# A change to a kernel

A Trainium2 kernel in raw Bass. Each change is traced through the code before it is run; then its result is given, and at the end why.

## The inputs

From the reference program:

~~~python
D_MODEL = 1024
BATCH = 1
SEQ = 256
DEPTH = 2
NORM_EPS = 1e-6
GLA_HEADS = 4
GLA_DV = D_MODEL // 8
GLA_DK = GLA_DV // 2
GLA_LOWRANK = 16
GLA_TAU = 16.0
GLA_CHUNK = 64
NSA_HEADS = 8
NSA_KV_GROUPS = 2
NSA_HEAD_DIM = D_MODEL // 16
CMP_BLOCK = 32
CMP_STRIDE = 16
CMP_HIDDEN = 4 * NSA_HEAD_DIM
SEL_BLOCK = 64
N_SELECT = 8
WINDOW = 512
Q_BLOCK = 128
D_INNER = 2 * D_MODEL
SSM_HEAD_DIM = 64
SSM_HEADS = D_INNER // SSM_HEAD_DIM
SSM_GROUPS = 4
SSM_STATE = 128
CONV_K = 4
SSM_CHUNK = 64
CONV_CH = D_INNER + 2 * SSM_GROUPS * SSM_STATE
FFN_DENSE = ((8 * D_MODEL // 3 + 127) // 128) * 128
N_EXPERTS = 8
TOP_K = 2
FFN_EXPERT = 7 * D_MODEL // 2
N_EVEN = (DEPTH + 1) // 2
N_ODD = DEPTH // 2
HYB_SPLITS = (GLA_HEADS * GLA_DK, GLA_HEADS * GLA_DK, GLA_HEADS * GLA_DV, GLA_LOWRANK, GLA_HEADS * GLA_DV,
              NSA_HEADS * NSA_HEAD_DIM, 6 * NSA_KV_GROUPS * NSA_HEAD_DIM, 3 * NSA_HEADS)
HYB_IN = sum(HYB_SPLITS)
SSM_SPLITS = (D_INNER, CONV_CH, SSM_HEADS)
def setup_inputs(seed=0):
    out = dict(first_inputs(seed))
    for name, value in second_inputs(seed + 1).items():
        if name != "x":
            out[name + "_2"] = value
    return out
def setup_inputs(seed=0):
    import zlib
    import numpy as np
    out = dict(_drawn_inputs(seed))
    spreads = {}
    factors = {'gla_gk_bias': 5.545,
     'nsa_cmp_pe': 5.256,
     'dense_mod_b': 2.887,
     'ssm_conv_b': 4.995,
     'ssm_d': 3.194,
     'moe_mod_b': 2.681,
     'gdn_norm_g_2': 8.0,
     'ffn_conv_b_2': 8.0}
    for name, (base, spread) in spreads.items():
        noise = np.random.default_rng([zlib.crc32(name.encode()), seed]).standard_normal(out[name].shape)
        drawn = base * np.exp(spread * noise) if base else spread * noise
        out[name] = __import__('jax').numpy.asarray(drawn.astype(out[name].dtype))
    for name, factor in factors.items():
        out[name] = (out[name] * factor).astype(out[name].dtype)
    return out
~~~

## The kernel

This version passes the check below. Parts that the changes do not touch are left out, as marked.

~~~python
import numpy as np
import concourse.bass as bass
from concourse import mybir
from concourse.alu_op_type import AluOpType as ALU
from contextlib import ExitStack, contextmanager
F32 = mybir.dt.float32
R32 = mybir.dt.float32r
AF = mybir.ActivationFunctionType
AX = mybir.AxisListType
D = 1024
T = 256
KC = 8
SLOT = 528 * 8
NSLOT = 3
# ... lines 15 to 65 left out
    c["place"] = np.concatenate([np.tile(np.arange(NE) * CAP, (128, 2)), NOWHERE + p[:, None] + np.array([[0, 128]]), p[:, None] % 32 == np.arange(NE)[None, :]], 1)
# ... lines 67 to 72 left out
        self.value, self.place, self.left = {}, {}, {}
class Signal:
    def __init__(self, book, sem, name, by=1):
        self.book, self.sem, self.name, self.by, self.n = book, sem, name, by, 0
    def up(self, event=None):
        self.n += self.by
        if event is not None:
            self.book.value[self.name, event] = self.n
        return self.sem, self.by
    def mark(self, event):
        self.book.value[self.name, event] = self.n
    def at(self, event):
        if self.book.counting:
            return self.sem, self.book.value.get((self.name, event), 1)
        return self.sem, self.book.value[self.name, event]
    def now(self):
        return self.sem, self.n
class Done:
    def then_inc(self, *sem):
        return self
DONE = Done()
NOTHING = (None, 0)
class Engine:
    def __init__(self, e):
        self.e, self.passed = e, {}
    def wait_ge(self, sem, n):
        if n > self.passed.get(sem, 0):
            self.passed[sem] = n
            if self.e:
                self.e.wait_ge(sem, n)
    def matmul(self, o, lhsT, rhs, start=True, stop=True, skip=False):
        return self.e.matmul(o, lhsT, rhs, start=start, stop=stop, skip_group_check=skip) if self.e else DONE
    def transpose(self, o, i, ident):
        n = i.shape[0]
        return self.e.transpose(o, i, ident[0:n, 0:n]) if self.e else DONE
    def activation(self, o, i, f, **kw):
        return self.e.activation(o, i, f, **kw) if self.e else DONE
    def table(self):
        return self.e.preload_act_table_set("natural_log_exp_and_others") if self.e else DONE
    def tensor_tensor(self, o, a, b, op):
        return self.e.tensor_tensor(o, a, b, op) if self.e else DONE
    def tensor_scalar(self, o, a, s1, op0, s2=None, op1=None):
        if not self.e:
            return DONE
        return self.e.tensor_scalar(o, a, s1, None, op0) if op1 is None else self.e.tensor_scalar(o, a, s1, s2, op0, op1)
    def scalar_tensor_tensor(self, o, a, s, b, op0, op1):
        return self.e.scalar_tensor_tensor(o, a, s, b, op0, op1) if self.e else DONE
    def product_sum(self, o, a, b, total):
        return self.e.scalar_tensor_tensor(o, a, 1.0, b, ALU.mult, ALU.mult, accum_out=total) if self.e else DONE
# ... lines 122 to 124 left out
        return self.e.tensor_reduce(o, i, AX.X, op, negate=negate) if self.e else DONE
# ... lines 126 to 135 left out
    def dma_start(self, o, i):
        return self.e.dma_start(o, i) if self.e else DONE
# ... lines 138 to 159 left out
    def __init__(self, i, t, was, signal=None, landed=NOTHING):
        self.i, self.t, self.was, self.landing, self.landed = i, t, was, signal, landed
class Ring:
# ... lines 163 to 166 left out
        self.now = [None] * len(self.tensors)
        self.next = 0
    def take(self, key, i=None):
        if i is None:
            i, self.next = self.next, (self.next + 1) % len(self.tensors)
        was = self.book.left.get((self.name, self.now[i]), NOTHING)
        assert self.book.counting or self.now[i] is None or was is not NOTHING, (self.now[i], key)
        self.now[i] = key
        self.book.place[self.name, key] = i
        return Place(i, self.tensors[i], was, self.landings[i] if self.landings else None)
    def of(self, key):
        i = self.book.place.get((self.name, key), 0) if self.book.counting else self.book.place[self.name, key]
        landed = self.landings[i].at(key) if self.landings else NOTHING
        return Place(i, self.tensors[i], NOTHING, None, landed)
    def leave(self, key, signal):
        self.book.left[self.name, key] = signal.now()
# ... lines 183 to 188 left out
    def take(self, key):
        i = self.numbers[self.k % len(self.numbers)]
        self.k += 1
        return self.ring.take(key, i)
# ... lines 193 to 207 left out
def run(gen):
    for _ in gen:
# ... lines 210 to 216 stand in the diff
        a, b = self.of
        v = slot[:, 0:a * b].rearrange("p (a b) -> p a b", b=b)
        v = v[:, self.ks, self.cs]
        return v.rearrange("p a (g b) -> p a g b", g=2) if self.apart else v
# ... lines 221 to 223 left out
def row_units(key, width, c0, per, last=True):
    return [Unit(key, (KC, width), slice(k, k + per), slice(c0, c0 + 512), last and k + per == KC) for k in range(0, KC, per)]
# ... lines 226 to 237 left out
class Units:
    def __init__(self, S, name, units, size, stack=None, slots=None, buffers=None, depth=NUNIT):
# ... lines 240 to 242 left out
        self.S, self.name, self.units = S, name, list(units)
        self.slots = slots or c.slots
# ... lines 245 to 256 left out
    def whole(self, buf, n):
        u = self.units[n]
        b = 2 * u.apart or u.b
        return buf[:, n % self.depth, 0:u.a * b].rearrange("p (a b) -> p a b", b=b)
    def place(self, u):
        return u.home() if u.home else self.slots.of(u.key)
# ... lines 263 to 269 stand in the diff
    def low_signal(self, n):
        return self.S.g if n in self.on_gpsimd else self.S.v
    def split_lo(self, e, n):
        u, S = self.units[n], self.S
        s = self.place(u)
        e.wait_ge(*S.a.at((self.name, "hi", n)))
        e.tensor_tensor(self.view(self.lo, n), u.raw(s.t), self.view(self.hi, n).bitcast(F32), ALU.subtract).then_inc(*self.low_signal(n).up((self.name, "lo", n)))
        if u.last and not u.home:
            self.slots.leave(u.key, self.low_signal(n))
    def parts(self, e, n):
        e.wait_ge(*self.low_signal(n).at((self.name, "lo", n)))
        return self.whole(self.hi, n), self.whole(self.lo, n)
    def used(self, n):
        self.S.t.mark((self.name, "used", n))
    def columns(self, e, n, hT, hTl, o, c0=0, w=128, ready=None, idle=0):
        hi, lo = self.parts(e, n)
        idle_products(self.S.c, e, o[:, 0:128], idle)
        for k in range(KC):
            if ready:
                e.wait_ge(*ready(k))
            x, y = hi[:, k, c0:c0 + w], lo[:, k, c0:c0 + w]
            e.matmul(o, x, hT[:, k, :], k == 0, False)
            e.matmul(o, x, hTl[:, k, :], False, False)
            m = e.matmul(o, y, hT[:, k, :], False, k == KC - 1)
        return m
    def rows(self, e, n, hT, hTl, o, h):
        hi, lo = self.parts(e, n)
        ks = self.units[n].ks
# ... lines 298 to 321 left out
class Kit:
    def __init__(self, nc, io, cn, out):
        self.nc, self.io, self.cn, self.out = nc, io, cn, out
# ... lines 325 to 328 left out
        psum = [self.ctx.enter_context(nc.psum_tensor(f"ps{i}", [128, 512], F32)) for i in range(8)]
        self.psum = self.ring("psum", psum)
        self.banks = self.pool(range(8))
        slots = self.sb("slots", [128, NSLOT, SLOT])
        self.slot = [slots[:, i, :] for i in range(NSLOT)]
        self.slots = self.ring("slots", self.slot, "weights")
        self.K = {}
        self.X = self.sb("X", [128, 2, D])
        self.xnr = self.put(0, "xnr", [128, KC, T], R32)
        self.xn = self.sb("xn", [128, 2, D])
# ... lines 339 to 346 left out
    def put(self, at, name, shape, dt=F32):
        with self.above(at) as stack:
            return self.sb(name, shape, stack, dt)
    def event_signal(self, name, by=1):
        s = Signal(self.book, self.ctx.enter_context(self.nc.semaphore(name)), name, by)
        self.signals.append(s)
        return s
    def ring(self, name, tensors, landing=None):
# ... lines 355 to 362 left out
        self.K[name] = self.sb("k_" + (as_ or name), [128, self.cn[name].shape[1]], stack)
# ... lines 364 to 373 left out
    def load(self, e, key, src, of, pieces=None, slots=None):
        s = (slots or self.slots).take(key)
        e.wait_ge(*s.was)
        a, b = of
        v = s.t[:, 0:a * b].rearrange("p (a b) -> p a b", b=b)
        for o, i in pieces(v) if pieces else [(v, src)]:
            e.dma_start(o, i).then_inc(*s.landing.up(key))
    def columns(self, e, key, w, c0, n, slots=None):
        self.load(e, key, w[:, c0:c0 + n].rearrange("(k p) n -> p k n", p=128), (KC, n), slots=slots)
    def whole(self, e, key, w, slots=None):
# ... lines 384 to 386 left out
    def rows(self, e, key, w, r0, n, slots=None):
# ... lines 388 to 398 left out
def norm_vector(c, e, S, h):
    e.wait_ge(*S.a.at(("rst", h)))
    e.tensor_scalar(c.xn[:, h, :], c.X[:, h, :], c.rst[:, h:h + 1], ALU.mult).then_inc(*S.v.up(("xn", h)))
def idle_products(c, e, o, n):
    for _ in range(n):
        e.matmul(o, c.K["ident"][:, 0:o.shape[0]], c.K["ident"][:, :])
def turn_tensor(c, e, S, src, ready, idle=(0, 0)):
    e.wait_ge(*c.ident_landed.at("ident"))
    for n in range(4):
        h, k0 = n // 2, n % 2 * 4
        ps = c.banks.take((S.name, "turned", n))
        e.wait_ge(*ps.was)
        if n % 2 == 0:
            idle_products(c, e, ps.t[:, 0:128], idle[n // 2])
        e.wait_ge(*ready[n * len(ready) // 4])
        for k in range(4):
            m = e.transpose(ps.t[:, k * 128:(k + 1) * 128], src[:, h, (k0 + k) * 128:(k0 + k + 1) * 128], c.K["ident"])
        m.then_inc(*S.t.up(("turned", n)))
# ... lines 417 to 425 left out
def modulated_vector(c, e, S, name, hT, hTl, h):
    s1, s2 = c.s12[name]
    e.wait_ge(*columns_ready(c, name))
    e.wait_ge(*S.t.at(("turned", 2 * h)))
    for j in (4 * h, 4 * h + 1):
        n, i0, k, hs, x = modulated_piece(c, j)
        ps = c.psum.of((S.name, "turned", n))
        for i in range(2):
            e.tensor_scalar(x[:, i, :], ps.t[:, (i0 + i) * 128:(i0 + i + 1) * 128], s1[:, k + i:k + i + 1], ALU.mult, s2[:, k + i:k + i + 1], ALU.add).then_inc(*S.v.up(("modulated", j)))
    c.psum.leave((S.name, "turned", 2 * h), S.v)
def modulated_low(c, e, S, hT, hTl, h):
    for j in range(4 * h, 4 * h + 4):
        _, _, k, hs, x = modulated_piece(c, j)
        e.wait_ge(*S.a.at(("HT", j)))
        e.tensor_tensor(hTl[:, k:k + 2, hs], x, hT[:, k:k + 2, hs].bitcast(F32), ALU.subtract).then_inc(*S.v.up(("HT", j)))
def modulated_scalar(c, e, S, name, hT, h, own_first=False):
    s1, s2 = c.s12[name]
    e.wait_ge(*columns_ready(c, name))
    def high(j):
        n, i0, k, hs, x = modulated_piece(c, j)
        e.wait_ge(*(S.v if n % 2 == 0 else S.a).at(("modulated", j)))
        e.activation(hT[:, k:k + 2, hs], x, AF.Copy).then_inc(*S.a.up(("HT", j)))
    for j in (4 * h + 2, 4 * h + 3):
        if not own_first:
            high(j - 2)
        n, i0, k, hs, x = modulated_piece(c, j)
        ps = c.psum.of((S.name, "turned", n))
        e.wait_ge(*S.t.at(("turned", n)))
        for i in range(2):
            e.activation(x[:, i, :], ps.t[:, (i0 + i) * 128:(i0 + i + 1) * 128], AF.Identity, scale=s1[:, k + i:k + i + 1], bias=s2[:, k + i:k + i + 1]).then_inc(*S.a.up(("modulated", j)))
    c.psum.leave((S.name, "turned", 2 * h + 1), S.a)
    for j in range(4 * h if own_first else 4 * h + 2, 4 * h + 4):
        high(j)
# ... lines 459 to 461 left out
        ps = c.psum.of((S.name, "turned", n))
# ... lines 463 to 468 left out
        ps = c.psum.of((S.name, "turned", n))
        e.wait_ge(*S.a.at(("HT", n)))
        e.tensor_tensor(hTl[:, k0:k0 + 4, hs], ps.t[:, :].rearrange("p (a t) -> p a t", t=128), hT[:, k0:k0 + 4, hs].bitcast(F32), ALU.subtract).then_inc(*S.v.up(("HT", n)))
        c.psum.leave((S.name, "turned", n), S.v)
def project_tensor(c, e, S, U, hi, lo, first, tiles, ready, banks=None, begin=None, after=None):
# ... lines 474 to 518 left out
def project_quarters(c, e, S, U, hi, lo, first, tiles, ready, banks=None, begin=None, after=None, hold=2):
# ... lines 520 to 563 left out
def gated_vector(c, e, S, U, name, then):
# ... lines 565 to 567 left out
    e.wait_ge(*S.t.at(("turned", 3)))
    for h in range(2):
        for i in range(2):
            cs = slice(i * 512, (i + 1) * 512)
            ps = c.psum.of((S.name, U.name, "sum", h, i))
            if h and i:
                norm_vector(c, e, then, 0)
            e.wait_ge(*S.t.at((U.name, "sum", h, i)))
            e.tensor_tensor(c.xn[:, h, cs], ps.t[:, :], g[:, cs], ALU.mult).then_inc(*S.v.up())
            c.psum.leave((S.name, U.name, "sum", h, i), S.v)
# ... lines 578 to 583 stand in the diff
    for n in ("causal", "tie", "iota", "before", "ident"):
        c.const(n)
    ones = c.ones = c.sb("ones", [128, 128])
    parts = {
# ... lines 588 to 601 left out
    vec = c.vec = {}
    cols, count = {}, {}
    for block, ps in parts.items():
        count[block] = sum(s.shape[0] for _, s in ps)
        cols[block] = c.sb("v_" + block, [128, count[block]])
        at = 0
# ... lines 608 to 610 left out
    now, later = ("c", "a", "m"), ("b", "g0", "f0", "h0", "g1", "f1", "h1", "ln")
    sc, sc_e, gcol = c.sb("sc", [128, KC]), c.sb("sc_e", [128, KC]), c.sb("gcol", [128, KC])
    c.ssq, c.rst, c.eps = c.sb("ssq", [128, 2]), c.sb("rst", [128, 2]), c.sb("eps", [128, 1])
    gates = c.gates = [c.put(4 * i, f"gate{i}", [128, D]) for i in range(3)]
    s12 = c.s12 = {}
    for i, n in enumerate(("hyb", "dense", "ssm", "moe")):
        s12[n] = [c.put(12 + i / 16 + j / 32, f"s{j + 1}_{n}", [128, KC]) for j in range(2)]
    for l in range(2):
        for i in (1, 2):
            s12[f"ln{i}{l}"] = [vec[f"ln{i}_{n}{l}"] for n in ("g", "b")]
    scrow = c.put(12.5, "scrow", [128, D])
    beside = c.put(16.5, "beside", [128, 2, D])
    p3 = c.put(66.5, "p3", [128, 4, D])
# ... lines 624 to 645 stand in the diff
        at = 0
        for _, s in parts[b]:
            e.dma_start(rows[b][at:at + s.shape[0], :], s).then_inc(*rows_landed[b].up("rows"))
            at += s.shape[0]
    def scalar(e):
# ... lines 651 to 653 left out
        e.activation(sc_e[:, :], vec["c"], AF.Exp, scale=-1.0).then_inc(*S.a.up("exp"))
        rows_of(e, "a")
        for i in range(2):
            ps = c.psum.of(("scrow", i))
# ... lines 658 to 664 stand in the diff
        n = count[b]
        e.wait_ge(*ps.was)
        e.wait_ge(*ident_landed.at("ident"))
        e.wait_ge(*rows_landed[b].at("rows"))
        e.transpose(ps.t[:, 0:n], rows[b][0:n, :], K["ident"]).then_inc(*S.t.up(("cols", b)))
    def turned(e, b):
        ps = c.psum.of(("cols", b))
        e.wait_ge(*S.t.at(("cols", b)))
        e.tensor_copy(cols[b][:, :], ps.t[:, 0:count[b]]).then_inc(*S.v.up(("cols", b)))
        c.psum.leave(("cols", b), S.v)
    def spread(e, sig, name, ready, cols, pool):
        for i in range(2):
            ps = pool.take((*name, i))
            e.wait_ge(*ps.was)
            e.wait_ge(*ident_landed.at("ident"))
# ... lines 680 to 683 left out
            m.then_inc(*sig.up((*name, i)))
    def column_done(e, sig, name, part):
        s1, s2 = s12[name]
        s_ = s1 if part else s2
        e.wait_ge(*sig.now())
        e.wait_ge(*S.v.at(("cols", "m")))
        e.tensor_tensor(s_[:, :], s_[:, :], vec[name + "_mod_b"][:, part * 8:part * 8 + 8], ALU.add).then_inc(*sig.up(("mod", name, part)))
        if part:
            e.wait_ge(*sig.now())
            e.scalar_tensor_tensor(s1[:, :], s1[:, :], 1.0, vec[name + "_norm"], ALU.add, ALU.mult).then_inc(*sig.up(("mod", name, "cols")))
    def tensor(e):
        turn(e, "c", c.banks)
# ... lines 696 to 702 stand in the diff
        e.tensor_scalar(sc_e[:, :], sc_e[:, :], 1.0, ALU.add).then_inc(*S.v.up())
        e.wait_ge(*S.v.now())
        e.reciprocal(sc_e[:, :], sc_e[:, :]).then_inc(*S.v.up())
# ... lines 706 to 730 stand in the diff
        e.memset(ones[:, :], 1.0).then_inc(*S.g.up("ones"))
        e.memset(c.eps[:, :], EPS).then_inc(*S.g.up("eps"))
    def jobs():
        for name, slot, third, which in SIDE:
            chunks = [(p, k) for p in which for k in range(KC)]
            yield name, slot, [beside[:, 0, :], beside[:, 1, :], gates[third][:, :]], chunks
    def side_gpsimd(e, me):
        free = [S.t.at(("cols", now[-1])), NOTHING, NOTHING]
        for name, slot, bufs, chunks in jobs():
# ... lines 740 to 742 left out
            def get(n):
                part, k = chunks[n]
                e.wait_ge(*free[n % 3])
                e.dma_start(bufs[n % 3], w[part, k * 128:(k + 1) * 128, :]).then_inc(*beside_landed[n % 3].up((name, n)))
# ... lines 747 to 762 left out
    def side_vector(e, me):
        spread_before = NOTHING
        for name, slot, bufs, chunks in jobs():
            s1, s2 = s12[name]
            yield
            yield
            for n, (part, k) in enumerate(chunks):
                yield
                e.wait_ge(*S.a.at("scrow"))
# ... lines 772 to 774 left out
                e.product_sum(bufs[n % 3], bufs[n % 3], scrow[:, :], (s2, s1, gcol)[part][:, k:k + 1]).then_inc(*side.v.up((name, n)))
# ... lines 776 to 782 left out
                e.tensor_tensor(gcol[:, :], gcol[:, :], vec[name + "_mod_b"][:, 16:24], ALU.add).then_inc(*side.v.up(("gcol", name)))
                yield
                yield
                if name == "hyb":
                    e.wait_ge(*S.t.at(("cols", later[-1])))
# ... lines 788 to 794 left out
    def side_tensor(e, me):
        for name, slot, bufs, chunks in jobs():
            yield
            yield
            for n, (part, k) in enumerate(chunks):
# ... lines 800 to 802 left out
                if part < 2:
                    me.done.add((name, ("cols", part)))
                    continue
                yield
# ... lines 807 to 812 stand in the diff
    S.sync, S.tensor, S.vector, S.scalar, S.gpsimd = sync, tensor, vector, scalar, gpsimd
    return S
def hybrid(c):
    io, K, X, xn, vec, ones = c.io, c.K, c.X, c.xn, c.vec, c.ones
    F = c.first
    S = c.hyb = Stage(c, "hyb")
    v, a, t, g = S.v, S.a, S.t, S.g
    W = io["hyb_w_in"][0]
# ... lines 821 to 845 left out
    ph.close()
# ... lines 847 to 853 stand in the diff
    units[-1].last, units[-3].last = True, False
# ... lines 855 to 865 left out
    U = Units(S, "in", units, 1024, pg)
# ... lines 867 to 880 left out
    bk1, bk2, bs = c.pool(range(3)), c.pool([4, 3]), c.pool([3])
# ... lines 882 to 896 stand in the diff
        c.columns(e, "hyb_kv", W, 2320, 256)
        c.columns(e, "hyb_kw", W, 2576, 280)
        for j in range(2):
            c.load(e, ("hyb_w1", j), io["nsa_cmp_w1"][0][j].rearrange("(i p) n -> p i n", p=128), (16, 256))
        for r in (0, 4):
            c.rows(e, ("hyb_out", r), io["hyb_w_out"][0], r * 128, 4)
    def gpsimd(e):
        e.wait_ge(*F.v.at("early"))
# ... lines 905 to 915 left out
        e.wait_ge(*gla_landed.at("consts"))
# ... lines 917 to 933 stand in the diff
            return
# ... lines 935 to 941 stand in the diff
            ps = bk2.take(("hyb_pe", j))
            e.wait_ge(*ps.was)
# ... lines 944 to 950 stand in the diff
                what, dst, f = ("r", rs, AF.Silu) if n < QK else ("v", va, AF.Copy)
                ps = c.psum.of(("hyb", what, h))
                e.wait_ge(*t.at((what, h)))
                e.activation(dst[:, h, :], ps.t[:, :], f).then_inc(*a.up((what, h)))
                c.psum.leave(("hyb", what, h), a)
            return
        ps = c.psum.of(("hyb_tile", n))
        x = ps.t[:, 0:256]
        if QK <= n < QK + 2:
            e.wait_ge(*t.at(("tile", n)))
            e.activation(q2[:, n - QK, :], x, AF.Copy, scale=0.125).then_inc(*a.up(("q2", n - QK)))
        elif Q <= n < C:
            e.wait_ge(*t.at(("tile", n)))
            e.activation(qT[:, n - Q, :], x, AF.Copy, scale=0.125).then_inc(*a.up(("qT", n - Q)))
        elif n in (KV0, KV1):
            j = 0 if n == KV0 else 1
            e.wait_ge(*t.at(("tile", n)))
            e.activation(kb[j][:, :], x, AF.Copy).then_inc(*a.up(("kb", j)))
        elif n in (KV0 + 1, KV1 + 1):
# ... lines 970 to 973 left out
            e.activation(vT[j][:, :], x, AF.Copy).then_inc(*a.up(("vT", j)))
        elif n == GT:
            e.wait_ge(*t.at(("tile", n)))
            e.activation(vT[1][0:24, :], ps.t[0:24, 0:256], AF.Exp, scale=-1.0).then_inc(*a.up("gt"))
        else:
            return
# ... lines 980 to 986 stand in the diff
            c.psum.leave(("hyb_tile", n), v)
        elif QK + 2 <= n < V:
            e.wait_ge(*t.at(("tile", n)))
            e.tensor_copy(k2[:, n - QK - 2, :], ps.t[:, 0:256]).then_inc(*v.up(("k2", n - QK - 2)))
            c.psum.leave(("hyb_tile", n), v)
# ... lines 992 to 998 left out
            c.psum.leave(("hyb_tile", n), v)
# ... lines 1000 to 1157 left out
        ps = bk1.take(("hyb_vb", j))
# ... lines 1159 to 1164 left out
        ps = c.psum.of(("hyb_vb", j))
# ... lines 1166 to 1169 left out
        ps = bk1.take("hyb_gt")
# ... lines 1171 to 1176 left out
        ps = c.psum.of("hyb_gt")
# ... lines 1178 to 1194 left out
        ps = bk2.take(("nsa_hx", j))
# ... lines 1196 to 1203 left out
        ps = c.psum.of(("nsa_hx", j))
# ... lines 1205 to 1209 left out
        ps = bk2.take("nsa_hid")
# ... lines 1211 to 1217 left out
        ps = c.psum.of("nsa_hid")
# ... lines 1219 to 1245 left out
        ps = bk2.take("nsa_kcT")
# ... lines 1247 to 1253 left out
        ps = bk2.take("nsa_vct")
# ... lines 1255 to 1260 left out
        ps = c.psum.of("nsa_kcT")
# ... lines 1262 to 1264 left out
        ps = c.psum.of("nsa_vct")
# ... lines 1266 to 1269 left out
        ps = [bk2.take(("nsa_Sc", gi)) for gi in range(2)]
# ... lines 1271 to 1314 left out
        ps = bk2.take("nsa_pc")
# ... lines 1316 to 1321 left out
        ps = c.psum.of("nsa_pc")
# ... lines 1323 to 1381 left out
        ps = bkb[br].take(("nsa_p", br, hf, hd))
# ... lines 1383 to 1390 left out
        ps = c.psum.of(("nsa_p", br, hf, hd))
# ... lines 1392 to 1397 left out
        ps = bkb[br].take(("nsa_o", br, hf))
# ... lines 1399 to 1415 left out
        ps = c.psum.of(("nsa_o", br, hf))
# ... lines 1417 to 1554 left out
    def mix_scalar(e, ks):
        for k in ks:
            ps = c.psum.of(("hyb_mT", k))
            e.wait_ge(*t.at(("mT", k)))
            e.activation(mh[:, k, :], ps.t[:, 0:256], AF.Copy).then_inc(*a.up(("mh", k)))
    def mix_vector(e, ks):
        for k in ks:
            ps = c.psum.of(("hyb_mT", k))
            e.wait_ge(*a.at(("mh", k)))
            e.tensor_tensor(ml[:, k, :], ps.t[:, 0:256], mh[:, k, :].bitcast(F32), ALU.subtract).then_inc(*v.up(("ml", k)))
# ... lines 1565 to 1568 left out
    def tensor(e):
# ... lines 1570 to 1578 left out
        project_quarters(c, e, S, O, mh, ml, 0, [[k] for k in range(8)], lambda k: v.at(("ml", k)), [[5, 6], [7, 2]], None, out_after)
        c.side_banks = c.banks
        c.side_t.until(("hyb", "rows"))
# ... lines 1582 to 1591 stand in the diff
            beside_scalar(e, n - AHEAD - 1)
            tile_scalar(e, n - AHEAD)
# ... lines 1594 to 1598 left out
        O.split_hi(e, 3)
        O.split_hi(e, 4)
        mix_scalar(e, range(4, 8))
        for n in range(5, 8):
# ... lines 1603 to 1614 stand in the diff
            if 4 <= n < 12:
                c.vectors_vector(e, n - 4)
# ... lines 1617 to 1645 left out
    S.sync, S.tensor, S.vector, S.scalar, S.gpsimd = sync, tensor, vector, scalar, gpsimd
# ... lines 1647 to 1668 left out
def dense(c):
    io, X, xn = c.io, c.X, c.xn
    before = c.hyb
    S = c.dense = Stage(c, "dense")
    v, a, t, g = S.v, S.a, S.t, S.g
    hT, hTl_ = c.put(24.5, "HT1", [128, KC, T], R32), c.put(32.5, "HTl1", [128, KC, T], R32)
    sg = [c.put(40.5 + i, f"sg{i}", [128, T]) for i in range(2)]
    hTh, hTl = c.put(42.5, "hTh", [128, 22, T], R32), c.put(64.5, "hTl", [128, 22, T], R32)
    units = pair_units("dense", FF)
    NU = len(units)
    U = Units(S, "w", units + down_units("dense", 22), 2048, buffers=[c.put(at, f"u{n}_dense_w", [128, 3, 2048], R32) for n, at in (("h", 86.5), ("l", 110.5))])
# ... lines 1680 to 1689 left out
        turn_tensor(c, e, S, xn, [v.at(("xn", 0)), v.at(("xn", 1))], (6, 5))
# ... lines 1691 to 1696 left out
                U.columns(e, n, hT, hTl_, ps.t[:, 0:256], f * 128, ready=lambda k: v.at(("HT", 4 + k // 2)), idle=0 if n or f else 6).then_inc(*t.up(("tile", n, f)))
            U.used(n)
        project_tensor(c, e, S, U, hTh, hTl, NU, [[2 * k, 2 * k + 1] for k in range(11)], lambda k: v.at(("hTl", k)))
# ... lines 1700 to 1706 left out
        e.tensor_tensor(hTl[:, i, :], sg[i % 2][:, :], hTh[:, i, :].bitcast(F32), ALU.subtract).then_inc(*v.up(("hTl", i)))
# ... lines 1708 to 1778 left out
def mamba(c):
    io, K, X, xn, vec, ones, gates = c.io, c.K, c.X, c.xn, c.vec, c.ones, c.gates
# ... lines 1781 to 1783 left out
    W = io["ssm_w_in"][0]
# ... lines 1785 to 1799 left out
    unit_of = {m: n for n, m in enumerate(tiles)}
    Y_AT = (16, 19, 22, 25, 28, 32, 36, 39)
    AT = {}
    def place(n, *what):
        AT.setdefault(n, []).append(what)
# ... lines 1805 to 1830 left out
    xT, xt = c.put(42.5, "xT", [128, 16, T]), c.put(58.5, "xt", [128, 16, 2, 128])
# ... lines 1832 to 1847 left out
    landed = c.event_signal("ssm_consts_landed", 16)
# ... lines 1849 to 2019 left out
    def part_vector(e, what, i):
# ... lines 2021 to 2083 left out
    def parts(part, e, n):
        for what in AT.get(n, ()):
            part(e, what[0], what[1] if len(what) > 1 else None)
# ... lines 2087 to 2143 left out
def experts(c):
    io, K, X, xn, ones, gates = c.io, c.K, c.X, c.xn, c.ones, c.gates
# ... lines 2146 to 2148 left out
    HT = c.put(98.5, "HT3", [128, KC, T])
# ... lines 2150 to 2177 left out
    s1, s2 = c.s12["moe"]
# ... lines 2179 to 2197 left out
    def at(n):
        return n // PER, n % PER
# ... lines 2200 to 2702 left out
def layer(c, l):
    io, K, X, xn, ones, vec = c.io, c.K, c.X, c.xn, c.ones, c.vec
    before = c.again if l == 0 else c.layer0
    S, F = Stage(c, f"layer{l}"), Stage(c, f"layer{l}_ffn")
# ... lines 2707 to 2717 left out
    def at(kb, name, shape, dt=F32):
        return c.put(B + kb, f"{name}{l}", shape, dt)
# ... lines 2720 to 2733 left out
    qr, qk = at(80, "qr", [128, 8, T]), at(88, "qk", [128, 12, T])
# ... lines 2735 to 2753 left out
    unit_of = {m: n for n, m in enumerate(tiles)}
# ... lines 2755 to 2766 left out
    def place(n, *what):
        AT.setdefault(n, []).append(what)
# ... lines 2769 to 2784 left out
    place(7, "first_level")
# ... lines 2786 to 2798 stand in the diff
    place(13, "square", 1)
# ... lines 2800 to 2831 left out
    place(28, "attended", 1)
# ... lines 2833 to 2838 stand in the diff
    columns_landed, tables_landed, rows_landed, S.rows2_landed = [c.event_signal(f"{n}{l}_landed", 16) for n in ("columns", "tables", "norm1_rows", "norm2_rows")]
# ... lines 2840 to 2853 left out
    def gpsimd(e):
# ... lines 2855 to 2868 left out
        for i, n in enumerate(("gdn_dt_bias_2", "gdn_a_log_2")):
            e.dma_start(hcol[0:4, i:i + 1], io[n][l].rearrange("(p a) -> p a", a=1)).then_inc(*columns_landed.up("columns"))
# ... lines 2871 to 2881 left out
        for i in range(22):
# ... lines 2883 to 2885 left out
            if i == 8:
                e.wait_ge(*v.at(("X", "rows", 1)))
# ... lines 2888 to 2892 left out
    def parts(part, e, n):
        for what in AT.get(n, ()):
            part(e, *what)
    def tile_tensor(e, n):
# ... lines 2897 to 2902 left out
        elif what == "ab":
            ps = bx.take(key("ab"))
            e.wait_ge(*ps.was)
            U.columns(e, n, hT, hTl, ps.t[0:36, 0:256], 0, 36, lambda k: v.at(("HT", 4 + k // 2 if l else 2 + k // 4)), 5).then_inc(*t.up("ab"))
# ... lines 2907 to 3170 left out
    def part_vector(e, what, *i):
# ... lines 3172 to 3501 left out
    def ffn_place_free(e, n):
# ... lines 3503 to 3505 left out
        if n == 2:
            e.wait_ge(*v.at(("gdn", 1)))
            e.wait_ge(*g.at(("C", 6, 1)))
    def scalar(e):
# ... lines 3510 to 3535 left out
        for n in range(FFN_EARLY, len(FU) + AHEAD):
# ... lines 3537 to 3539 left out
            if 0 <= m < NF and m % 2:
                for f in range(2):
                    i = m - 1 + f
                    for what, x, k, r in (("cg", cg, m - 1, i), ("cu", cu, m, 22 + i)):
# ... lines 3544 to 3547 left out
                        e.activation(x[i % 3][:, :], ps.t[:, 0:256], AF.Identity, scale=w2_[:, r:r + 1], bias=wb[:, r:r + 1]).then_inc(*a.up((what, i)))
# ... lines 3549 to 3563 left out
    def vector(e):
# ... lines 3565 to 3567 left out
            turned_vector(c, e, S, hT, hTl)
# ... lines 3569 to 3579 stand in the diff
        mix_vector(e, range(4, 8))
        for n in range(5, 8):
            O.split_lo(e, n)
        normed_vector(e, "X", O, F, f"ln1{l}", hF, hFl)
# ... lines 3584 to 3620 left out
def program(nc, io, cn, out):
# ... lines 3622 to 3625 left out
    def sync(e):
        for s in stages:
            s.sync(e)
        for h in range(2):
            e.wait_ge(*last.v.at((last.x_event, h)))
            e.dma_start(out[0][h * 128:(h + 1) * 128, :], c.X[:, h, :]).then_inc(*x_out.up("out"))
# ... lines 3632 to 3667 left out
NAMES = ['x', 'c', 'hyb_norm', 'hyb_mod_w', 'hyb_mod_b', 'hyb_w_in', 'gla_gk_up', 'gla_gk_bias', 'gla_out_norm', 'nsa_cmp_pe',
# ... lines 3669 to 3671 left out
         'w_in_2', 'gdn_conv_w_2', 'gdn_a_log_2', 'gdn_dt_bias_2', 'gdn_norm_g_2', 'w_out_2', 'ln1_g_2', 'ln1_b_2', 'w_up_2',
         'ffn_conv_w_2', 'ffn_conv_b_2', 'w_down_2', 'ln2_g_2', 'ln2_b_2']
def laid_out(name, a):
    if name in ("hyb_mod_w", "dense_mod_w", "ssm_mod_w", "moe_mod_w"):
        a = a.reshape(1, D, 3, D).transpose(0, 2, 3, 1)
    elif name == "moe_w_gu":
        a = a.reshape(NE, KC, 128, 14, 512).transpose(0, 3, 2, 1, 4).reshape(1, NE, 14, 128, KC * 512)
    elif name == "moe_w_down":
        a = a.reshape(NE, 7, 4, 128, D).transpose(0, 1, 3, 2, 4).reshape(1, NE, 7, 128, 4 * D)
    return np.ascontiguousarray(a)
def kernel(**inputs):
# ... lines 3683 to 3686 left out
    for n in NAMES:
        a = laid_out(n, np.asarray(inputs[n]))
        arrays["in_" + n] = a
        io[n] = nc.dram_tensor("in_" + n, a.shape, mybir.dt.float32, kind="ExternalInput").ap()
# ... lines 3691 to 3697 left out
~~~

## The check

Each version is built for the chip and then run in the instruction-level simulator with its race detector on. The run must end, and the outputs must be finite and agree with the reference within bounds. A version can fail by a data race, a semaphore race, a deadlock, NaN or inf, wrong values, a read of memory that it has not written, or a refusal by the build. The simulator fills memory that was never written with NaN and refuses most reads of bytes that still belong to an earlier tile.

## Change 1, to the kernel above

~~~diff
--- before.py
+++ after.py
@@ -210,7 +210,7 @@
         pass
 class Unit:
     def __init__(self, key, of, ks, cs, last, home=None, apart=0):
-        self.apart = apart
+        self.apart, self.landed = apart, None
         self.key, self.of, self.ks, self.cs, self.last, self.home = key, of, ks, cs, last, home
         self.a, self.b = ks.stop - ks.start, cs.stop - cs.start
     def raw(self, slot):
@@ -263,7 +263,7 @@
     def split_hi(self, e, n):
         u, S = self.units[n], self.S
         s = self.place(u)
-        e.wait_ge(*s.landed)
+        e.wait_ge(*(u.landed() if u.landed else s.landed))
         if n >= self.depth:
             e.wait_ge(*S.t.at((self.name, "used", n - self.depth)))
         e.activation(self.view(self.hi, n), u.raw(s.t), AF.Copy).then_inc(*S.a.up((self.name, "hi", n)))
@@ -578,6 +578,7 @@
             e.wait_ge(*S.v.now())
             e.tensor_tensor(c.X[:, h, cs], c.X[:, h, cs], c.xn[:, h, cs], ALU.add).then_inc(*S.v.up(("X", h)))
     S.v.mark("gated")
+HYB_TURNED = ((0, 1), (2, 4), (3, 5), (6, 7))
 def first(c):
     io, K, X, xn = c.io, c.K, c.X, c.xn
     S = c.first = Stage(c, "first")
@@ -624,22 +625,28 @@
     rows = {b: beside[:, 0, i * 128:(i + 1) * 128] for i, b in enumerate(now)}
     rows.update({b: gates[0][:, i * 128:(i + 1) * 128] for i, b in enumerate(later)})
     ident_landed, x_landed = c.event_signal("ident_landed", 16), c.event_signal("x_landed", 16)
-    const_landed, p3_landed = c.event_signal("const_landed", 16), [c.event_signal(f"p3{i}_landed", 16) for i in range(3)]
+    const_landed, p3_landed = c.event_signal("const_landed", 16), [c.event_signal(f"p3{i}_landed", 16) for i in range(4)]
+    scale_landed = [c.event_signal(f"mod{i}_landed", 16) for i in range(6)]
     rows_landed = {b: c.event_signal(f"rows_{b}_landed", 16) for b in parts}
     c.ident_landed, c.x_landed, c.const_landed = ident_landed, x_landed, const_landed
     side = c.side = Stage(c, "side")
     beside_landed = [c.event_signal(f"beside{i}_landed", 16) for i in range(3)]
     W = io["hyb_mod_w"][0]
     src = lambda part, k, n: W[part, k * 128:(k + n) * 128, :].rearrange("(a p) n -> p a n", p=128)
-    LATE = ((0, 2), (2, 1), (3, 1))
     def sync(e):
         e.dma_start(K["ident"][:, :], c.cn["ident"]).then_inc(*ident_landed.up("ident"))
-        c.load(e, ("hyb_mod", 0), src(0, 0, 4), (4, D))
-        c.load(e, ("hyb_mod", 1), src(0, 4, 4), (4, D))
-        e.dma_start(X[:, :, :], io["x"][0].rearrange("(h p) d -> p h d", p=128)).then_inc(*x_landed.up("x"))
-        c.load(e, ("hyb_mod", 2), src(1, 0, 4), (4, D))
-        for (k, n), sig in zip(LATE, p3_landed):
-            e.dma_start(p3[:, k:k + n, :], src(1, 4 + k, n)).then_inc(*sig.up("p3"))
+        for i in range(3):
+            s = c.slots.take(("hyb_mod", i))
+            s.landing.mark(("hyb_mod", i))
+            e.wait_ge(*s.was)
+            x = s.t[:, 0:4 * D].rearrange("p (a b) -> p a b", b=D)
+            for j in range(2):
+                e.dma_start(x[:, 2 * j:2 * j + 2, :], src(i // 2, i % 2 * 4 + 2 * j, 2)).then_inc(*scale_landed[2 * i + j].up("mod"))
+            if i == 0:
+                e.dma_start(X[:, :, :], io["x"][0].rearrange("(h p) d -> p h d", p=128)).then_inc(*x_landed.up("x"))
+        for k in range(4):
+            e.dma_start(p3[:, k:k + 1, :], src(1, 4 + k, 1)).then_inc(*p3_landed[k].up("p3"))
+    def consts_sync(e):
         for n in ("causal", "tie", "iota", "before"):
             e.dma_start(K[n][:, :], c.cn[n]).then_inc(*const_landed.up("consts"))
     def rows_of(e, b):
@@ -658,7 +665,10 @@
             e.wait_ge(*S.t.at(("scrow", i)))
             e.activation(scrow[:, i * 512:(i + 1) * 512], ps.t[:, :], AF.Copy).then_inc(*S.a.up("scrow"))
             c.psum.leave(("scrow", i), S.a)
-        for b in now[2:] + later:
+        for b in now[2:]:
+            rows_of(e, b)
+    def later_scalar(e):
+        for b in later:
             rows_of(e, b)
     def turn(e, b, pool):
         ps = pool.take(("cols", b))
@@ -696,7 +706,17 @@
         spread(e, S.t, ("scrow",), S.v.at("sc"), sc, c.banks)
         for b in now[1:]:
             turn(e, b, c.banks)
-        turn_tensor(c, e, c.hyb, xn, [c.hyb.v.at(("xn", h)) for h in range(2)], (10, 0))
+        for n in range(4):
+            ps = c.psum.take((c.hyb.name, "turned", n), (5, 6, 7, 2)[n])
+            e.wait_ge(*ps.was)
+            if n == 0:
+                idle_products(c, e, ps.t[:, 0:128], 10)
+            for h in range(2):
+                e.wait_ge(*c.hyb.v.at(("xn", h)))
+                for i in range(2):
+                    k = HYB_TURNED[n][i]
+                    m = e.transpose(ps.t[:, i * T + h * 128:i * T + (h + 1) * 128], xn[:, h, k * 128:(k + 1) * 128], K["ident"])
+            m.then_inc(*c.hyb.t.up(("turned", n)))
     def vector(e):
         turned(e, "c")
         e.wait_ge(*S.a.at("exp"))
@@ -706,25 +726,27 @@
         e.wait_ge(*S.v.now())
         e.tensor_tensor(sc[:, :], sc_e[:, :], vec["c"], ALU.mult).then_inc(*S.v.up("sc"))
         e.wait_ge(*S.a.at("scrow"))
-        for part in range(2):
-            for k in range(8):
-                if part and k >= 4:
-                    if k == 4:
-                        for b in now[1:]:
-                            turned(e, b)
-                        column_done(e, S.v, "hyb", 0)
-                        for h in range(2):
-                            norm_vector(c, e, c.hyb, h)
-                    e.wait_ge(*p3_landed[max(0, k - 5)].at("p3"))
-                    x = p3[:, k - 4, :]
-                else:
-                    piece = ("hyb_mod", 2 * part + k // 4)
-                    s = c.slots.of(piece)
-                    e.wait_ge(*s.landed)
-                    x = s.t[:, k % 4 * D:(k % 4 + 1) * D]
-                e.product_sum(x, x, scrow[:, :], s12["hyb"][1 - part][:, k:k + 1]).then_inc(*S.v.up())
-                if k % 4 == 3 and not (part and k == 7):
-                    c.slots.leave(piece, S.v)
+        for b in now[1:2]:
+            turned(e, b)
+        for n in range(16):
+            part, k = n // 8, n % 8
+            piece = ("hyb_mod", n // 4)
+            if n == 4:
+                for b in now[2:]:
+                    turned(e, b)
+                for h in range(2):
+                    norm_vector(c, e, c.hyb, h)
+            if n < 12:
+                e.wait_ge(*scale_landed[n // 2].at("mod"))
+                x = c.slots.of(piece).t[:, n % 4 * D:(n % 4 + 1) * D]
+            else:
+                e.wait_ge(*p3_landed[n - 12].at("p3"))
+                x = p3[:, n - 12, :]
+            e.product_sum(x, x, scrow[:, :], s12["hyb"][1 - part][:, k:k + 1]).then_inc(*S.v.up())
+            if n in (3, 7, 11):
+                c.slots.leave(piece, S.v)
+            if n == 8:
+                column_done(e, S.v, "hyb", 0)
         S.v.mark("early")
         column_done(e, S.v, "hyb", 1)
     def gpsimd(e):
@@ -807,6 +829,7 @@
                 yield
                 spread(e, side.t, ("gate", name), side.v.at(("gcol", name)), gcol, c.side_banks)
                 me.done.add((name, "rows"))
+    c.consts_sync, c.later_scalar = consts_sync, later_scalar
     c.vectors_tensor = lambda e, i, pool: turn(e, later[i], pool)
     c.vectors_vector = lambda e, i: turned(e, later[i])
     c.side_gpsimd, c.side_vector, c.side_tensor = side_gpsimd, side_vector, side_tensor
@@ -847,7 +870,11 @@
     gla_landed, nsa_landed = c.event_signal("gla_consts_landed", 16), c.event_signal("nsa_consts_landed", 16)
     pg = c.above(86)
     hT, hTl = c.sb("HT0", [128, KC, T], pg, R32), c.sb("HTl0", [128, KC, T], pg, R32)
-    units = [Unit("hyb_r", (KC, 528), slice(0, KC), slice(0, 16), False)] + row_units("hyb_r", 528, 16, 2)
+    units = row_units("hyb_r", 528, 16, 2)
+    units.insert(3, Unit("hyb_r", (KC, 528), slice(0, KC), slice(0, 16), False))
+    r_landed = [c.event_signal(f"hyb_r{i}_landed", 16) for i in range(4)]
+    for u in units:
+        u.landed = lambda i=(u.ks.stop - 1) // 2: r_landed[i].at("r")
     units += column_units("hyb_qk", 512, 128) + row_units("hyb_v", 512, 0, 2) + column_units("hyb_q", 512, 128)
     units += column_units("hyb_c", 256, 128) + column_units("hyb_kv", 256, 128)
     units += column_units("hyb_kw", 280, 128, 256) + column_units("hyb_kw", 280, 128, 0, 256)
@@ -882,15 +909,23 @@
     bkb, bt = [c.pool([5, 6, 7]), c.pool([0, 1, 2])], c.pool([0, 1])
     SLOPE = [2.0 ** -(i + 1) for i in range(8)]
     NU = len(U)
-    LR, R, QK, V, Q, C, KV0, GT, KV1 = 0, 1, 5, 9, 13, 17, 19, 21, 22
+    LR, QK, V, Q, C, KV0, GT, KV1 = 3, 5, 9, 13, 17, 19, 21, 22
+    RS = (0, 1, 2, 4)
+    in_rows = lambda n: n in RS or V <= n < Q
     def heads(dst):
         for gi in range(2):
             for k in range(KC):
                 yield (dst[:, k, :].rearrange("p (r g d) -> p g r d", g=2, d=64)[:, gi, :, :],
                        W[k * 128:(k + 1) * 128, 1552 + gi * 256:1552 + (gi + 1) * 256].rearrange("p (r d) -> p r d", d=64))
     def sync(e):
-        c.columns(e, "hyb_r", W, 1024, 528)
+        s = c.slots.take("hyb_r")
+        s.landing.mark("hyb_r")
+        e.wait_ge(*s.was)
+        r = s.t[:, 0:KC * 528].rearrange("p (k n) -> p k n", n=528)
+        for i in range(4):
+            e.dma_start(r[:, 2 * i:2 * i + 2, :], W[i * 256:(i + 1) * 256, 1024:1552].rearrange("(k p) n -> p k n", p=128)).then_inc(*r_landed[i].up("r"))
         c.columns(e, "hyb_qk", W, 0, 512)
+        c.consts_sync(e)
         c.columns(e, "hyb_v", W, 512, 512)
         c.load(e, "hyb_q", None, (KC, 512), heads)
         c.columns(e, "hyb_c", W, 2064, 256)
@@ -917,17 +952,45 @@
         e.tensor_tensor(rs8, rs8, bc(onr[:, :], 1, 8), ALU.mult).then_inc(*g.up("rsn"))
         c.follow(e, "hyb_out")
         S.g.mark("end")
+    xt = xn[:, :, :].rearrange("p h d -> p (h d)").rearrange("p (k t) -> p k t", t=T)
+    xk_of = lambda n: xt[:, 2 * n:2 * n + 2, :]
+    def modulated(e, k):
+        s1, s2 = c.s12["hyb"]
+        n = [k in ks for ks in HYB_TURNED].index(True)
+        at = HYB_TURNED[n].index(k)
+        ps = c.psum.of((S.name, "turned", n))
+        x, i = xt[:, k, :], ps.t[:, at * T:(at + 1) * T]
+        e.wait_ge(*t.at(("turned", 3)))
+        if n > 1:
+            e.activation(x, i, AF.Identity, scale=s1[:, k:k + 1], bias=s2[:, k:k + 1]).then_inc(*a.up(("modulated", k)))
+        else:
+            e.tensor_scalar(x, i, s1[:, k:k + 1], ALU.mult, s2[:, k:k + 1], ALU.add).then_inc(*v.up(("modulated", k)))
+        if at:
+            c.psum.leave((S.name, "turned", n), a if n > 1 else v)
+    def high(e, n):
+        for k in (2 * n, 2 * n + 1):
+            e.wait_ge(*(v if k in HYB_TURNED[0] + HYB_TURNED[1] else a).at(("modulated", k)))
+        e.activation(hT[:, 2 * n:2 * n + 2, :], xk_of(n), AF.Copy).then_inc(*a.up(("HT", n)))
+    def low(e, n):
+        e.wait_ge(*a.at(("HT", n)))
+        e.tensor_tensor(hTl[:, 2 * n:2 * n + 2, :], xk_of(n), hT[:, 2 * n:2 * n + 2, :].bitcast(F32), ALU.subtract).then_inc(*v.up(("HT", n)))
     def tile_tensor(e, n):
         c.side_t.step()
-        if R <= n < QK or V <= n < Q:
+        if in_rows(n):
             what = "r" if n < QK else "v"
-            n0 = R if n < QK else V
+            n0 = 0 if n < QK else V
+            if n == 0:
+                e.wait_ge(*F.v.at(("mod", "hyb", "cols")))
             for h in range(2):
                 if n == n0:
                     ps = bk1.take(("hyb", what, h))
                     e.wait_ge(*ps.was)
+                    if n == 0 and h == 0:
+                        idle_products(c, e, ps.t[:, 0:128], 6)
                 else:
                     ps = c.psum.of(("hyb", what, h))
+                if n in RS:
+                    e.wait_ge(*v.at(("HT", RS.index(n))))
                 m = U.rows(e, n, hT, hTl, ps.t[:, :], h)
                 m.then_inc(*t.up((what, h)))
             U.used(n)
@@ -935,7 +998,7 @@
         w = {LR: 16, GT: 24}.get(n, 128)
         ps = bk1.take(("hyb_tile", n))
         e.wait_ge(*ps.was)
-        U.columns(e, n, hT, hTl, ps.t[0:w, 0:256], 0, w, lambda k: v.at(("HT", 4 + k // 2)), 6 if n == 0 else 0).then_inc(*t.up(("tile", n)))
+        U.columns(e, n, hT, hTl, ps.t[0:w, 0:256], 0, w, lambda k: v.at(("HT", k // 2))).then_inc(*t.up(("tile", n)))
         U.used(n)
         if C <= n < KV0:
             j = n - C
@@ -944,7 +1007,7 @@
             e.wait_ge(*nsa_landed.at("consts"))
             e.transpose(ps.t[0:64, 0:32], pe_sb[:, j, :], K["ident"]).then_inc(*t.up(("pe", j)))
     def tile_scalar(e, n):
-        if R <= n < QK or V <= n < Q:
+        if in_rows(n):
             if n not in (QK - 1, Q - 1):
                 return
             for h in range(2):
@@ -980,7 +1043,7 @@
         c.psum.leave(("hyb_tile", n), a)
     def tile_vector(e, n):
         c.side_v.step()
-        ps = None if R <= n < QK or V <= n < Q else c.psum.of(("hyb_tile", n))
+        ps = None if in_rows(n) else c.psum.of(("hyb_tile", n))
         if n == LR:
             e.wait_ge(*t.at(("tile", n)))
             e.tensor_copy(lrT[:, :], ps.t[0:16, 0:256]).then_inc(*v.up("lrT"))
@@ -1582,10 +1645,18 @@
         S.t.mark("end")
     def scalar(e):
         norm_scalar(c, e, S, [c.x_landed.at("x")] * 2)
-        modulated_scalar(c, e, S, "hyb", hT, 0)
+        c.later_scalar(e)
         U.split_hi(e, 0)
-        modulated_scalar(c, e, S, "hyb", hT, 1)
+        e.wait_ge(*F.v.at(("mod", "hyb", "cols")))
+        high(e, 0)
+        modulated(e, 3)
+        modulated(e, 5)
+        high(e, 1)
         U.split_hi(e, 1)
+        high(e, 2)
+        modulated(e, 6)
+        modulated(e, 7)
+        high(e, 3)
         for n in range(AHEAD, NU + AHEAD):
             if n < NU:
                 U.split_hi(e, n)
@@ -1603,12 +1674,18 @@
             O.split_hi(e, n)
         S.a.mark("end")
     def vector(e):
-        modulated_vector(c, e, S, "hyb", hT, hTl, 0)
-        modulated_vector(c, e, S, "hyb", hT, hTl, 1)
-        modulated_low(c, e, S, hT, hTl, 0)
+        e.wait_ge(*F.v.at(("mod", "hyb", "cols")))
+        e.wait_ge(*t.at(("turned", 3)))
+        modulated(e, 0)
+        modulated(e, 1)
         U.split_lo(e, 0)
-        modulated_low(c, e, S, hT, hTl, 1)
+        low(e, 0)
+        modulated(e, 2)
+        modulated(e, 4)
+        low(e, 1)
         U.split_lo(e, 1)
+        low(e, 2)
+        low(e, 3)
         for n in range(AHEAD, NU + AHEAD):
             if n < NU:
                 U.split_lo(e, n)
@@ -2786,13 +2863,15 @@
     place(8, "kd")
     place(21, "last_conv", 11)
     SOLVE = 9
+    for r in range(4):
+        place(unit_of["qk", r] + 1, "rotate", r)
     for n in range(7):
         place(SOLVE + 2 * n, "cx", n)
         if n:
             place(SOLVE + 2 * n + 1, "px", n)
         if 0 < n < 6:
             place(SOLVE + 2 * n + 2, "xt", n)
-    for r in range(8):
+    for r in range(4, 8):
         place(unit_of["qk", r] + 1, "rotate", r)
     place(11, "square", 0)
     place(13, "last_conv", 3)
@@ -2833,6 +2912,7 @@
     place(28, "out_lo", 1)
     place(28, "out_hi", 2)
     LAST = max(AT) + 1
+    PARTS_FIRST = (4, SOLVE)
     bx, bsolve, batt = c.pool(range(3)), c.pool(range(3, 6)), c.pool(range(6, 8))
     gcw = vec[f"gconv{l}"]
     w01, w2_, wb = vec[f"fconv{l}"], vec[f"fconv2{l}"], vec[f"fconvb{l}"]
@@ -3569,11 +3649,14 @@
         for n in range(LAST):
             if EARLY <= n + LEAD < NU:
                 U.split_lo(e, n + LEAD)
+            if n in PARTS_FIRST:
+                parts(part_vector, e, n)
             if n < NU:
                 tile_vector(e, n)
             if l and n in (13, 15):
                 rows_vector(e, before.rows2_landed, t, "before", n // 15)
-            parts(part_vector, e, n)
+            if n not in PARTS_FIRST:
+                parts(part_vector, e, n)
         mix_vector(e, range(4))
         for n in range(2, 5):
             O.split_lo(e, n)
~~~

### Trace

1. Hunks in order.
 - `Unit` gains `landed`; `split_hi` waits on `u.landed()` when set.
 - `HYB_TURNED` is a constant over the eight column chunks.
 - `first` allocates four `p3` semaphores and six `mod{i}_landed`. `sync` splits each `hyb_mod` slot load in two, and `consts_sync` and `later_scalar` are deferred.
 - `first.tensor` transposes `xn` into banks 5, 6, 7, 2.
 - `first.vector` has one 16-trip loop.
 - In `hybrid`, the `hyb_r` units are reordered, four `r_landed` semaphores are added, LR moves to 3 and RS = (0,1,2,4). New `modulated` writes in place in `xn`, `high` and `low` read it, and the tile, scalar and vector preludes change.
 - In `layer`, `rotate` 0..3 is placed before the solve parts, and `PARTS_FIRST = (4, 9)` applies on the vector stream.

2. Modulation weights. For i=0,1,2, j=0,1 the load is `src(i // 2, i % 2 * 4 + 2 * j, 2)`: i=0 gives part 0 chunks 0-3, i=1 gives part 0 chunks 4-7, i=2 gives part 1 chunks 0-3.
 - The reader at n=0 waits `scale_landed[0]`; n=7 waits index 3 and reads slot column 3; n=11 waits index 5; n=12 and n=15 read `p3` 0 and 3, chunks 4 and 7 of part 1.
 - One DMA increments each semaphore, so its 16 cannot be filled by another transfer, as the Trainium skill's DMA page requires.
 - A piece takes 4096 of 4224 floats.

3. Slot bookkeeping. `s.landing.mark(("hyb_mod", i))` records 0, so `slots.of(piece)` finds a value. `hyb_r` takes slot 0 again and waits `s.was`, left by `S.v` at n=3, whose count covers products 0-3. `hyb_qk` takes slot 1 after n=7. The slot landing stays at 0 until an ordinary load raises it, so later counts agree.

4. Does LR, which reads all eight chunks, wait enough? Its `i=(8-1)//2` is 3 only. The ACT stream calls `split_hi` 0, 1, 2 first, which wait `r_landed` 0, 1, 2; LR is n=3, and unit 4 waits 3 again. `split_lo` waits the ACT `hi` event, which follows those waits. Unit 4 carries `last` and LR does not, so the slot is left after the final read.

5. Vector order in `first`. `turned("a")` needs the PE transpose after `scrow`, and its rows are issued before the `scrow` activations. `turned("m")` at n=4 needs rows that ACT issues after `scrow`, with no wait back on this vector point. `norm_vector` waits `rst` from `norm_scalar`, which needs X; X is issued after slot 0. `column_done(..., 0)` at n=8 follows all eight part-0 products and `("cols", "m")`. No cycle.

6. Transposes. Output columns are `i*T + h*128`: 0, 128, 256, 384 plus 128, exactly one 512-column fp32 bank. Before them, `c.banks` gave `c`=0, `scrow`=1,2, `a`=3, `m`=4; banks 5, 6, 7 are fresh. Bank 2 waits on `("scrow", 1)`, left by ACT after its copy. The idle products write bank 5 on the same engine after `ident` has been waited on.

7. In-place `xn`. Could `modulated` overwrite a chunk still being transposed? It waits `("turned", 3)`, incremented on the last transpose, and the Trainium skill's TensorE page says matmuls complete in program order. Vector writes chunks 0, 1, 2, 4 from banks 5, 6; ACT writes 3, 5, 6, 7 from banks 7, 2. No bank is read by both. Leaves occur at the second member: 1, 4, 5, 7. The view `xt[:, k, :]` covers floats 256k to 256k+255, disjoint per chunk.

8. Handshake of the two streams. ACT: hi 0, high 0 (needs v 1), mod 3, mod 5, high 1 (needs v 2), hi 1, high 2 (needs v 4), mod 6, mod 7, high 3. Vector: mod 0, mod 1, lo 0 (needs hi 0), low 0 (needs high 0), mod 2, mod 4, low 1 (needs high 1), lo 1 (needs hi 1), low 2, low 3. Each wait points to something already reachable. `s1` and `s2` are covered by the explicit `("mod", "hyb", "cols")` wait on both engines.

9. PE tiles. n=0 takes bank 0 for h=0 and bank 1 for h=1; n=1, 2 reuse them; n=3 takes bank 2, left by ACT after chunk 7; n=4 ends the r groups. LR sits in another bank, so its `first_mm` clear does not reach the r sums under the PSUM page's zero-region rule. Tile 5 takes bank 0 after ACT's r copy at QK-1=4. HT indices are 0, 1, 2, 3 for RS and `k // 2` for LR, all raised by `low`. The start flags in `rows` are left out.

10. Pool shift: `c.banks` has advanced 5 times, not 9. Could the hyb gate spread now wait on banks 5 and 6, held for the output sums, while `gated_vector` waits for the gate? The old count would next give 1 and 2, and bank 2 is also held by those sums, so the same cycle would exist if the spread came after the projection. `side_t.step()` runs in every tile and the hyb job is short, while `c.side_banks = c.banks` is set only after the projection. The earlier side pool is left out. If nothing else draws from it, dense then takes 5, 6, 7, 0: banks 5, 6 are left by gated h=0, and 7 by (1,0). Neither needs dense work on PE.

11. Deferred DMAs. Constants are raised on one semaphore, so a wait uses the full 64; their consumers' waits are left out. Later rows are issued by ACT before `split_hi(0)`, and `turn` waits `rows_landed[b]`. The printed `rows_of` lines show no dependency on later ACT work.

12. Layer. The AT order change applies to every engine calling `parts`. On vector, parts 4 and 9 precede `tile_vector`. Part 9 contains `cx` 0, after first-level work at 7 and `kd` at 8. A part needing its own tile's vector result would hang; those bodies are left out and no printed line shows such a need.

13. Weighing. The riskiest new access is the in-place write of `xn`, closed by `e.wait_ge(*t.at(("turned", 3)))`. The remaining doubt is a hang through the bank shift or `PARTS_FIRST`, in unprinted code. The forecast is a pass.

Verdict before the run: it passes the check (chance of passing: 82 in 100).

### Result

The version passed the check.

## Why change 1 passed

A near version failed with a data race:

~~~text
PsumBankConflict: PSUM bank conflict (core 0): DVE READ(ps5) and the earlier Activation READ(ps5) both use PSUM bank 5, partitions 0-31, and nothing orders them: the earlier instruction is Activation instruction #41 and engine DVE is only synchronized with Activation instructions through #40.
Prior Instruction I-25206 : ACT Activation wait:S[hyb_tensor]>=4 out=[dt.float32@xn_set+768:[[2048, 128], [1, 256]]] in=[dt.float32@ps5_set+256:[[512, 128], [1, 256]], dt.float32@s2_hyb_set+3:[[8, 128], [1, 1]], dt.float32@s1_hyb_set+3:[[8, 128], [1, 1]], 0] func=ActivationFunctionType.Identity  update:S[hyb_scalar]++1
[cut]
~~~

From that version to this one (the hunks that bear on the fault; 10 others are left out):

~~~diff
--- before.py
+++ after.py
@@ -579,4 +579,5 @@
             e.tensor_tensor(c.X[:, h, cs], c.X[:, h, cs], c.xn[:, h, cs], ALU.add).then_inc(*S.v.up(("X", h)))
     S.v.mark("gated")
+HYB_TURNED = ((0, 1), (2, 4), (3, 5), (6, 7))
 def first(c):
     io, K, X, xn = c.io, c.K, c.X, c.xn
@@ -707,5 +708,5 @@
             turn(e, b, c.banks)
         for n in range(4):
-            ps = c.psum.take((c.hyb.name, "turned", n), 4 + n)
+            ps = c.psum.take((c.hyb.name, "turned", n), (5, 6, 7, 2)[n])
             e.wait_ge(*ps.was)
             if n == 0:
@@ -714,16 +715,7 @@
                 e.wait_ge(*c.hyb.v.at(("xn", h)))
                 for i in range(2):
-                    k = 2 * n + i
+                    k = HYB_TURNED[n][i]
                     m = e.transpose(ps.t[:, i * T + h * 128:i * T + (h + 1) * 128], xn[:, h, k * 128:(k + 1) * 128], K["ident"])
             m.then_inc(*c.hyb.t.up(("turned", n)))
-        s, ps = c.slots.of(("hyb_mod", 2)), c.psum.take(("hyb_scale",), 3)
-        e.wait_ge(*ps.was)
-        w = scale_weights(s)
-        for k in range(KC):
-            e.wait_ge(*scale_landed[k // 4].at("scale"))
-            for j in range(4):
-                m = e.matmul(ps.t[:, j:j + 1], w[:, k, j * 128:(j + 1) * 128], sc[:, k:k + 1], k == 0, k == KC - 1, True)
-        m.then_inc(*S.t.up("scale"))
-        c.slots.leave(("hyb_mod", 2), S.t)
     def vector(e):
         turned(e, "c")
@@ -969,15 +957,22 @@
     def modulated(e, k):
         s1, s2 = c.s12["hyb"]
-        ps = c.psum.of((S.name, "turned", k // 2))
-        x, i = xt[:, k, :], ps.t[:, k % 2 * T:(k % 2 + 1) * T]
+        n = [k in ks for ks in HYB_TURNED].index(True)
+        at = HYB_TURNED[n].index(k)
+        ps = c.psum.of((S.name, "turned", n))
+        x, i = xt[:, k, :], ps.t[:, at * T:(at + 1) * T]
         e.wait_ge(*t.at(("turned", 3)))
-        if k % 2 and k > 1:
+        if n > 1:
             e.activation(x, i, AF.Identity, scale=s1[:, k:k + 1], bias=s2[:, k:k + 1]).then_inc(*a.up(("modulated", k)))
         else:
             e.tensor_scalar(x, i, s1[:, k:k + 1], ALU.mult, s2[:, k:k + 1], ALU.add).then_inc(*v.up(("modulated", k)))
+        if at:
+            c.psum.leave((S.name, "turned", n), a if n > 1 else v)
+    def high(e, n):
+        for k in (2 * n, 2 * n + 1):
+            e.wait_ge(*(v if k in HYB_TURNED[0] + HYB_TURNED[1] else a).at(("modulated", k)))
+        e.activation(hT[:, 2 * n:2 * n + 2, :], xk_of(n), AF.Copy).then_inc(*a.up(("HT", n)))
     def low(e, n):
         e.wait_ge(*a.at(("HT", n)))
         e.tensor_tensor(hTl[:, 2 * n:2 * n + 2, :], xk_of(n), hT[:, 2 * n:2 * n + 2, :].bitcast(F32), ALU.subtract).then_inc(*v.up(("HT", n)))
-        c.psum.leave((S.name, "turned", n), v)
     def tile_tensor(e, n):
         c.side_t.step()
@@ -1651,14 +1646,16 @@
     def scalar(e):
         norm_scalar(c, e, S, [c.x_landed.at("x")] * 2)
+        c.later_scalar(e)
         U.split_hi(e, 0)
         e.wait_ge(*F.v.at(("mod", "hyb", "cols")))
-        for n in range(4):
-            if n:
-                modulated(e, 2 * n + 1)
-            if n == 2:
-                U.split_hi(e, 1)
-            e.wait_ge(*v.at(("modulated", 2 * n)))
-            e.wait_ge(*(a if n else v).at(("modulated", 2 * n + 1)))
-            e.activation(hT[:, 2 * n:2 * n + 2, :], xk_of(n), AF.Copy).then_inc(*a.up(("HT", n)))
+        high(e, 0)
+        modulated(e, 3)
+        modulated(e, 5)
+        high(e, 1)
+        U.split_hi(e, 1)
+        high(e, 2)
+        modulated(e, 6)
+        modulated(e, 7)
+        high(e, 3)
         for n in range(AHEAD, NU + AHEAD):
             if n < NU:
@@ -1688,5 +1685,4 @@
         low(e, 1)
         U.split_lo(e, 1)
-        modulated(e, 6)
         low(e, 2)
         low(e, 3)
~~~

The tightest place is the hyb modulation, where ACT and DVE can read the transposed PSUM data at the same time. Inside `modulated` both wait only for `t.at(("turned", 3))`. The waits in `high` and `low` order some of the reads, but nothing orders DVE's reads of chunks 2 and 4 against ACT's reads of chunks 3 and 5.

In the near version bank `4 + n` held chunks `2 * n + i`. Chunks 2 and 3 therefore shared ps5, and `if k % 2 and k > 1` sent chunk 3 to ACT while chunk 2 stayed on DVE. The message fits: the ACT instruction reads `ps5_set+256` and writes `xn_set+768`, which is chunk 3. The DVE read is that of chunk 2, the only other chunk in ps5, which `modulated` gives to DVE. Both are reads at different columns, yet the checker refuses them. The PSUM skill page gives the same rule by bank × quadrant, with ScalarE-read against VectorE-read raising the collision on trn2.

In this version `HYB_TURNED = ((0, 1), (2, 4), (3, 5), (6, 7))` and `(5, 6, 7, 2)[n]` put each engine's chunks in its own banks. Chunks 0, 1, 2 and 4 lie in banks 5 and 6. Chunks 3, 5, 6 and 7 lie in banks 7 and 2. `if n > 1` picks the engine by group, so these modulation reads share no bank between engines. `high` and `low` read the `xn` copy in SBUF and touch no PSUM. Each group is left once, by the signal of the engine that read it.

The trace in hindsight. Step 7 decided it: banks 5 and 6 go to Vector, 7 and 2 to ACT, and "No bank is read by both". That is exactly the property whose absence stopped the near version, although step 13 named the in-place write of `xn` as the riskiest access. Step 10 on the side pool and step 12 on the part bodies rested on left-out lines, and steps 9 and 11 left the body of `rows` and the constants' waits open. The pass settles these doubts for the simulator: neither the bank shift nor `PARTS_FIRST` hangs, and the deferred constants and rows arrive in time.

To carry over. When a change splits the reads of transposed PSUM chunks between ScalarE and VectorE, list the bank and engine of every chunk: two unordered reads of one bank × quadrant conflict even at different columns.
